# A change to a kernel

A Trainium2 kernel in raw Bass. Each change is traced through the code before it is run; then its result is given, and at the end why.

## The inputs

From the reference program:

~~~python
D_MODEL = 1024
BATCH = 1
SEQ = 512
DEPTH = 1
HEAD_DIM = 64
N_ATTN_HEADS = 8
N_KV_GROUPS = 2
HEADS_PER_GROUP = N_ATTN_HEADS // N_KV_GROUPS
ATTN_WIDTH = N_ATTN_HEADS * HEAD_DIM
CONV_WIDTH = D_MODEL - ATTN_WIDTH
KV_WIDTH = N_KV_GROUPS * HEAD_DIM
N_BRANCH = 3
CMP_BLOCK = 32
CMP_STRIDE = 16
CMP_HIDDEN = 4 * HEAD_DIM
SEL_BLOCK = 64
SEL_TOPK = 16
WINDOW = 512
Q_BLOCK = 128
CONV_K = 3
D_FF = 4 * D_MODEL
IN_WIDTH = ATTN_WIDTH + 6 * KV_WIDTH + N_BRANCH * N_ATTN_HEADS + 3 * CONV_WIDTH
EPS = 1e-6
NEG = -1e30
FORCE_BONUS = 1e4
CHUNK = 64
N_MOD = 6
M_HEADS = 4
M_QK_DIM = 128
M_V_DIM = 256
M_QK_WIDTH = M_HEADS * M_QK_DIM
M_V_WIDTH = M_HEADS * M_V_DIM
CONV_WIDTH_2 = 4
A_HEADS = 8
Q_LORA = 384
KV_LORA = 256
QK_NOPE = 128
QK_ROPE = 64
V_HEAD = 128
A_V_WIDTH = A_HEADS * V_HEAD
ROPE_THETA = 10000.0
N_BRANCHES = 2
IN_SIZES = (M_QK_WIDTH, M_QK_WIDTH, M_V_WIDTH, M_V_WIDTH, M_HEADS, M_HEADS,
            Q_LORA, KV_LORA, QK_ROPE, N_BRANCHES * D_MODEL)
def setup_inputs(seed=0):
    out = dict(first_inputs(seed))
    for name, value in second_inputs(seed + 1).items():
        if name != "x":
            out[name + "_2"] = value
    return out
def setup_inputs(seed=0):
    import zlib
    import numpy as np
    out = dict(_drawn_inputs(seed))
    spreads = {}
    factors = {'g_q': 7.37,
     'g_k': 8.0,
     'b_cmp1': 8.0,
     'b_cmp2': 7.417,
     'g_out': 3.832,
     'g_ffn_norm': 3.667,
     'mod_b_2': 4.92,
     'norm1_g_2': 8.0,
     'conv_w_2': 2.841,
     'conv_b_2': 200.0,
     'igate_b_2': 200.0,
     'fgate_b_2': 7.639,
     'q_norm_g_2': 8.0,
     'kv_norm_g_2': 8.0,
     'w_uq_2': 4.741,
     'norm2_g_2': 7.352,
     'b_group_2': 7.872,
     'b_router_2': 26.764,
     'final_norm_g_2': 21.048}
    for name, (base, spread) in spreads.items():
        noise = np.random.default_rng([zlib.crc32(name.encode()), seed]).standard_normal(out[name].shape)
        drawn = base * np.exp(spread * noise) if base else spread * noise
        out[name] = __import__('jax').numpy.asarray(drawn.astype(out[name].dtype))
    for name, factor in factors.items():
        out[name] = (out[name] * factor).astype(out[name].dtype)
    return out
~~~

## The kernel

This version passes the check below. Parts that the changes do not touch are left out, as marked.

~~~python
from contextlib import ExitStack
import concourse.bass as bass
import numpy as np
from concourse import mybir
F32 = mybir.dt.float32
F32R = mybir.dt.float32r
I32 = mybir.dt.int32
ALU = mybir.AluOpType
ACT = mybir.ActivationFunctionType
AX = mybir.AxisListType
P = 128
T = 512
D = 1024
NT = T // P
KT = D // P
PC = 256
PIECE = KT * PC
# ... lines 18 to 29 left out
def ffn_pieces():
    return [(n, r, j) for r in range(FQ) for n in ("up", "down") for j in range(4)]
MOD_PIECES = 24
MH = 4
MV = 256
AH = 8
NE = 32
# ... lines 37 to 45 stand in the diff
    return ([("qk", j) for j in range(4)] + [("om", j) for j in range(4)] + [("vm", j) for j in range(4)]
            + [("c3", j) for j in range(3)]
            + [(n, j) for j in range(4) for n in ("gm", "bm")]
            + [("qn", 0), ("qn", 1), ("qr",), ("va",), ("kn",)]
            + [(n, j) for j in range(4) for n in ("ga", "ba")]
            + [("wout", j) for j in range(4)])
# ... lines 52 to 60 left out
def columns(fields):
    at, out = 0, {}
    for name, n in fields:
        out[name] = (at, at + n)
        at += n
    out["_"] = (0, at)
    return out
PAR = columns([("g_mix", 8), ("g_ffn", 8), ("g_out", 8), ("g_q", 1), ("g_k", 3), ("b_cmp1", 4), ("pe", 32),
# ... lines 69 to 74 stand in the diff
CON = columns([("ident", P), ("tri", P), ("one", 1), ("mhalf", 1)])
BIAS = columns([("alibi", NH * T), ("cmpb", NT * NH * 32), ("cmpm", NT * 32)])
def plan_groups():
# ... lines 78 to 143 left out
GRING = 3
# ... lines 145 to 175 left out
def build(nc, x, wp, par_d, con_d, smw_d, bias_d, par2_d, smw2_d, tab2_d, tab3_d, wexp, out):
    with ExitStack() as ctx:
        def sb(name, n, dt=F32):
            return ctx.enter_context(nc.sbuf_tensor(name, [P, n], dt))
        sems = {}
        def S(name):
            if name not in sems:
                sems[name] = ctx.enter_context(nc.semaphore(name))
            return sems[name]
        X = sb("X", NT * D)
        raw = sb("raw", 2 * PIECE)
        par = sb("par", PAR["_"][1])
        con = sb("con", CON["_"][1])
        smh, sml = sb("smh", SMW2["_"][1], F32R), sb("sml", SMW2["_"][1], F32R)
        st = sb("st", 384)
        arena = sb("arena", 18560)
        with ExitStack() as dense:
            def part(name, n, dt=F32R):
                return dense.enter_context(nc.sbuf_tensor(name, [P, n], dt))
# ... lines 195 to 202 stand in the diff
        Xv = X[:, :].rearrange("p (t n) -> p t n", t=NT)
        def AR(a, n):
            return arena[:, a:a + n]
        def cols(t, table, name):
            a, b = table[name]
            return t[:, a:b]
        ident = cols(con, CON, "ident")
        one = cols(con, CON, "one")
# ... lines 211 to 235 left out
        SP = AR(16512, 1024).rearrange("p (r n) -> p r n", r=2)
# ... lines 237 to 311 left out
        va = Xv
        Ch, Cl = Yhv, Ylv
        tga = AR(16384, 1024).rearrange("p (r n) -> p r n", r=2)
        tba = AR(15360, 1024).rearrange("p (r n) -> p r n", r=2)
        g1row = AR(4096, 1024)
        wtmp = AR(5120, 1024).rearrange("p (r n) -> p r n", r=2)
# ... lines 318 to 329 stand in the diff
            return AR(at[0] - n, n)
        def v3(n):
            return AT(NT * n).rearrange("p (t n) -> p t n", t=NT)
        Lg, gsh, gex, okey = v3(36), v3(4), v3(4), v3(4)
        oh_g, insh, key8, oh1, oh2, d2 = v3(4), v3(8), v3(8), v3(8), v3(8), v3(8)
        gmx, gsum, pg, km, m1, m2, e2, w1c, w2c = (AT(NT) for _ in range(9))
        slots = AT(8)
        ing4 = AT(NT * 32)
        A1, A2, Aa, Sl, Tmp = v3(32), v3(32), v3(32), v3(32), v3(32)
        cntc, nbc, pend = AT(1), AT(1), AT(1)
# ... lines 340 to 360 stand in the diff
        G = [ctx.enter_context(nc.psum_tensor(f"G{i}", [P, 512], F32)) for i in range(GRING)]
        SA = [ctx.enter_context(nc.psum_tensor(f"SA{i}", [P, 512], F32)) for i in range(2)]
        PB = [ctx.enter_context(nc.psum_tensor(f"PB{i}", [P, 512], F32)) for i in range(2)]
# ... lines 364 to 366 left out
        def wait_group(eng, what, i):
            eng.wait_ge(S("group_filled"), GIDX[what, i] + 1)
            return G[GIDX[what, i] % GRING]
        def free_group(ins, what, i):
            ins.then_inc(S("bank_freed_" + GROUPS[GIDX[what, i]][2]), 1)
        def wait_freed(eng, what, i):
            e, n = freed_count(GIDX[what, i])
            eng.wait_ge(S("bank_freed_" + e), n)
# ... lines 375 to 385 left out
        def wait_raw(eng, p):
            slot, loaded, count = raw_slot(p)
            eng.wait_ge(loaded, 16 * count)
# ... lines 389 to 391 left out
        aunits = [(q, h) for q in range(NT) for h in range(AH)]
        M0, A0 = len(units), len(units) + len(munits)
        MSCALE = 0.25 * 128 ** -0.5
        ASCALE = 192 ** -0.5
# ... lines 396 to 408 stand in the diff
            sp.dma_start(par[:, :], par_d).then_inc(S("par_loaded"), 16)
            sp.dma_start(smw, smw_d).then_inc(S("smw_loaded"), 16)
# ... lines 411 to 417 stand in the diff
                        wait_group(sp, "wo", 0)
                    if p[1] >= 2:
# ... lines 420 to 431 stand in the diff
                    sp.wait_ge(S("rows_normed"), 3 * NT)
                    sp.dma_start(x_spill, X[:, :]).then_inc(S("x_spilled"), 16)
                if p == ("vm", 0):
# ... lines 435 to 445 left out
                if p == ("wout", 0):
                    sp.wait_ge(S("values_summed"), A0 + len(aunits))
                    sp.dma_start(X[:, :], x_spill).then_inc(S("x_back"), 16)
                if n == 1:
# ... lines 450 to 471 stand in the diff
            sp.wait_ge(S("stored"), 16 * NT)
        @block.gpsimd
        def _(pool):
            c = [0]
            def own(ins):
                c[0] += 1
                ins.then_inc(S("pool_step"), 1)
                pool.wait_ge(S("pool_step"), c[0])
            def low(p):
                s = SPL[p]
                pool.wait_ge(S("high_split"), s + 1)
                pool.tensor_tensor(wl[:, split_slot(s)], wait_raw(pool, p), wh[:, split_slot(s)].bitcast(F32),
                                   ALU.subtract).then_inc(S("low_split"), 1)
# ... lines 485 to 491 left out
            rstd_of(rstd, ms, ss, NT, D).then_inc(S("rstd_x"), 1)
            pool.wait_ge(S("smh_done"), 1)
            pool.tensor_tensor(sml[:, 0:SMW["_"][1]], smw, smh[:, 0:SMW["_"][1]].bitcast(F32), ALU.subtract).then_inc(S("sml_done"), 1)
# ... lines 495 to 499 left out
            for j in range(2):
# ... lines 501 to 503 left out
                pool.tensor_tensor(rq, mq, mhalf.unsqueeze(2).to_broadcast([P, NT, 4]), ALU.pow).then_inc(S("rstd_q"), 1)
# ... lines 505 to 508 left out
            pool.tensor_tensor(rsk[0:32, :], msk[0:32, :], mhalf[0:32, :].to_broadcast([32, 2]), ALU.pow).then_inc(S("rstd_kc"), 1)
# ... lines 510 to 519 left out
            rstd_of(rstd, ms, ss, NT, D).then_inc(S("rstd_x"), 1)
# ... lines 521 to 525 left out
            rstd_of(rstd2, ms2, ss2, NT, D).then_inc(S("rstd_x"), 1)
            pool.wait_ge(S("smh_done"), 2)
            pool.tensor_tensor(sml[:, :], smw2, smh[:, :].bitcast(F32), ALU.subtract).then_inc(S("sml_done"), 1)
# ... lines 529 to 535 left out
            pool.tensor_tensor(rsc, msc, mhalf.to_broadcast([P, 8]), ALU.pow).then_inc(S("rstd_c"), 1)
            for p in sp_list[NC3 + 1:]:
                low(p)
            pool.wait_ge(S("ss_x"), 4)
# ... lines 540 to 564 stand in the diff
                        .then_inc(S(f"picked{t}"), 16)
            for t in range(NT):
                pool.wait_ge(S("ss_f"), t + 1)
                own(pool.tensor_scalar(msf[:, t:t + 1], ssf[:, t:t + 1], 1.0 / D, EPS, ALU.mult, ALU.add))
                pool.tensor_tensor(rsf[:, t:t + 1], msf[:, t:t + 1], mhalf, ALU.pow).then_inc(S("rstd_f"), 1)
        @block.scalar
        def _(act):
            c = [0]
            def own(ins):
                c[0] += 1
                ins.then_inc(S("act_step"), 1)
                act.wait_ge(S("act_step"), c[0])
            sp_list = split_pieces()
            def high(s):
# ... lines 579 to 582 left out
                act.activation(wh[:, split_slot(s)], wait_raw(act, sp_list[s]), ACT.Copy).then_inc(S("high_split"), 1)
# ... lines 584 to 591 left out
            def norm_rows(n, dst, factor):
                act.wait_ge(S("rstd_x"), n + 1)
                for t in (1, 2):
                    act.activation(dst[:, t, :], Xv[:, t, :], ACT.Copy, scale=factor[:, t:t + 1]).then_inc(S("rows_normed"), 1)
            def transposed_high(what, n, dst, scale):
                for f in range(n):
                    b = wait_group(act, what, f)
                    act.activation(dst[:, f, :], b[:, :], ACT.Copy, scale=scale[:, f:f + 1]).then_inc(S(what + "_high"), 1)
            squares(0, hraw, ss, None)
            act.wait_ge(S("par_loaded"), 16)
            act.activation(cond_t, cols(par, PAR, "c"), ACT.Tanh, scale=0.5).then_inc(S("cond_tanh"), 1)
            norm_rows(0, hraw, rstd)
            act.wait_ge(S("smw_loaded"), 16)
            act.activation(smh[:, 0:SMW["_"][1]], smw, ACT.Copy).then_inc(S("smh_done"), 1)
# ... lines 606 to 780 left out
            for f in range(5):
                b = wait_group(act, "cT2", f)
                act.activation(Ch[:, f, :], b[:, :], ACT.Copy, scale=cols(par, PAR2, "g_cq")[:, f:f + 1] if f < 3 else cols(par, PAR2, "g_ckv")[:, f - 3:f - 2]).then_inc(S("cT2_high"), 1)
# ... lines 784 to 801 left out
            def aunit(u):
                q, h = aunits[u]
                nk = (q + 1) * P
                act.wait_ge(S("score_biased"), A0 + u + 1)
                act.activation(SP3[:, u % 2, 0:nk], SP3[:, u % 2, 0:nk], ACT.Exp, scale=-1.0, bias=nmax2[:, u % 2:u % 2 + 1],
                               accum_out=rsum2[:, (q % 2) * 8 + h:(q % 2) * 8 + h + 1]).then_inc(S("probs_ready"), 1)
            for t in range(len(aunits) + 4):
                if t < len(aunits):
                    aunit(t)
                if t >= 11 and (t - 11) % 8 == 0:
                    q = (t - 11) // 8
                    for i in range(2):
                        b = wait_group(act, "yaT", 2 * q + i)
                        act.activation(Yhv[:, 4 * i:4 * i + 4, q * P:(q + 1) * P], b[:, :].rearrange("p (f n) -> p f n", f=4), ACT.Copy).then_inc(S("yaT_high"), 1)
            for j in range(4):
                high(s)
                s += 1
                for f in range(2):
                    i = 2 * j + f
                    b = wait_group(act, "ga", i)
# ... lines 822 to 826 left out
            for f in range(KT):
                act.wait_ge(S("merged_done"), f + 1)
                act.activation(Hhv[:, f, :], merged[:, f, :], ACT.Copy).then_inc(S("merged_high"), 1)
# ... lines 830 to 836 left out
            for i in range(2):
                b = wait_group(act, "g2r", i)
                r = slice(BS * i, BS * i + BS)
                free_group(act.activation(g2row[r, :], b[r, :], ACT.Copy, scale=0.5), "g2r", i)
            norm_rows(3, hraw3, rstd2)
            for f in range(KT):
                b = wait_group(act, "h3", f)
                act.activation(Hhv[:, f, :], b[:, :], ACT.Identity, scale=aff2[:, f:f + 1], bias=modv[:, 3, f:f + 1]).then_inc(S("h3_high"), 1)
            act.wait_ge(S("group_shifted"), 1)
# ... lines 846 to 861 stand in the diff
                        act.sem_inc(S(f"y_stored{u}"), 32)
            for t in range(NT):
                act.wait_ge(S("x_final"), t + 1)
                act.activation(r12[:, t, 0, :], Xv[:, t, :], ACT.Square, accum_out=ssf[:, t:t + 1]).then_inc(S("ss_f"), 1)
        @block.vector
        def _(dve):
            c = [0]
            def own(ins):
                c[0] += 1
                ins.then_inc(S("dve_step"), 1)
                dve.wait_ge(S("dve_step"), c[0])
# ... lines 873 to 880 left out
            def norm_rows(n, dst, factor):
                dve.wait_ge(S("rstd_x"), n + 1)
                for t in (0, 3):
                    dve.tensor_scalar(dst[:, t, :], Xv[:, t, :], factor[:, t:t + 1], None, ALU.mult).then_inc(S("rows_normed"), 1)
# ... lines 885 to 903 left out
            dve.tensor_reduce(ssqk[:, 0:16].rearrange("p (c o) -> p c o", o=1), AR(14464, 1024).rearrange("p (c d) -> p c d", d=HD), AX.X, ALU.add).then_inc(S("ss_k"), 1)
            dve.wait_ge(S("ss_k"), 1)
            pe = cols(par, PAR, "pe").rearrange("p (c b a) -> p c b a", c=2, b=2)
            for c4 in range(4):
                b = wait_group(dve, "cT", c4)
                for half in range(2):
                    r = slice(64 * half, 64 * half + 64)
                    for a in range(2):
                        src = b[r, 16 * a:16 * a + 496].rearrange("p (i s) -> p s i", s=16)[:, half:16:2, :]
# ... lines 913 to 940 left out
            for i in range(4):
                b = wait_group(dve, "cmp1", i)
                half = cpre[:, (i // 2) * 256:(i // 2 + 1) * 256]
# ... lines 944 to 1347 left out
            for j in range(4):
                for tp in range(2):
                    i = 2 * j + tp
                    b = wait_group(dve, "wout", i)
# ... lines 1352 to 1355 left out
                    free_group(dve.tensor_tensor(xs, xs, w, ALU.add), "wout", i)
            square_last(hraw3, ss2, "wout", 7)
            norm_rows(3, hraw3, rstd2)
            dve.wait_ge(S("tab3_loaded"), 16)
            ftmp3 = xgT.rearrange("p u k n -> p u (k n)")
            for f in range(KT):
                b = wait_group(dve, "h3", f)
                dve.wait_ge(S("h3_high"), f + 1)
                own(dve.tensor_scalar(ftmp3[:, f % 2, :], b[:, :], aff2[:, f:f + 1], modv[:, 3, f:f + 1], ALU.mult, ALU.add))
                free_group(dve.tensor_tensor(Hlv[:, f, :], ftmp3[:, f % 2, :], Hhv[:, f, :].bitcast(F32), ALU.subtract), "h3", f)
# ... lines 1366 to 1373 left out
            wait_freed(dve, "h3", KT - 1)
            b = wait_group(dve, "gr", 0)
            free_group(dve.tensor_copy(gr_rows, b[0:36, :]), "gr", 0)
# ... lines 1377 to 1381 left out
            dve.tensor_tensor(gsh, Lg[:, :, 0:4], bc(gmx, 4), ALU.subtract).then_inc(S("group_shifted"), 1)
# ... lines 1383 to 1391 left out
            dve.tensor_reduce(m2.unsqueeze(2), d2, AX.X, ALU.max).then_inc(S("second_ready"), 1)
# ... lines 1393 to 1406 left out
            own(dve.tensor_tensor(w1c, pg, gsum, ALU.mult))
            own(dve.tensor_tensor(w2c, w1c, e2, ALU.mult))
            b = wait_group(dve, "cnt", 0)
# ... lines 1410 to 1429 stand in the diff
                own(dve.tensor_reduce(slots[:, 4 * k:4 * k + 4].unsqueeze(2), Tmp, AX.X, ALU.add))
            own(dve.tensor_copy(dst_i[:, :], slots))
            own(dve.tensor_scalar(dst_ri[:, :], dst_i[:, :], BS - 1, None, ALU.bitwise_and))
            own(dve.tensor_copy(dst_r, dst_ri[:, :]))
            own(dve.tensor_tensor(dst_b, slots, dst_r, ALU.subtract))
            iota_b = cols(tab3, TAB3, "iota_b").unsqueeze(1).to_broadcast([P, 8, NBLK + 2])
            own(dve.tensor_tensor(block_tok, iota_b, dst_b.unsqueeze(2).to_broadcast([P, 8, NBLK + 2]), ALU.is_equal))
            own(dve.tensor_tensor(block_tok, block_tok, cols(tab3, TAB3, "tok").unsqueeze(2).to_broadcast([P, 8, NBLK + 2]), ALU.mult))
# ... lines 1438 to 1470 stand in the diff
                dve.scalar_tensor_tensor(Xv[:, t, :], r12[:, t, 1, :], w2c[:, t:t + 1], Xv[:, t, :], ALU.mult, ALU.add).then_inc(S("x_final"), 1)
                if t:
                    final(t - 1)
            final(NT - 1)
        @block.tensor
        def _(pe):
# ... lines 1477 to 1485 left out
            def filled(ins):
                ins.then_inc(S("group_filled"), 1)
# ... lines 1488 to 1496 left out
            def rows(what, p, act=None, kts=range(KT), names=None, ready=None):
                h, l = act or (Hhv, Hlv)
                a, b = (w.rearrange("p (k n) -> p k n", n=PC) for w in weights(p))
                for tp in range(2):
                    bank = group(what, names[tp] if names else tp)
                    for j in range(2):
                        t = 2 * tp + j
                        for k in kts:
                            if ready is not None and tp == j == 0:
                                pe.wait_ge(S("ffn_sq"), ready + k + 1)
# ... lines 1507 to 1809 left out
            for i in range(8):
                t, half = divmod(i, 2)
# ... lines 1812 to 1823 left out
            def ascores(u):
# ... lines 1825 to 1829 left out
                pe.matmul(SA[u % 2][:, 0:nk], qrT[r, h // 2, q * P:(q + 1) * P], krT[r, 0:nk], start=False, stop=True).then_inc(S("scores_ready"), 1)
            def aturned(u):
                q, h = aunits[u]
                pe.wait_ge(S("probs_ready"), M0 + u + 1)
                pe.wait_ge(S("pt_copied"), A0 + u - 1)
# ... lines 1835 to 1837 left out
            def avalues(u):
                q, h = aunits[u]
                pe.wait_ge(S("pt_copied"), A0 + u + 1)
# ... lines 1841 to 1886 left out
            for t in range(NT):
                for k in range(t + 1):
                    ins = pe.matmul(bank[:, 32 * t:32 * t + 32], tri if k == t else one.to_broadcast([P, P]), Aa[:, k, :], start=k == 0, stop=k == t)
            filled(ins)
            pe.wait_ge(S("nb_ready"), 1)
            bank = group("pstart", 0)
            pe.matmul(bank[:, 0:32], nbc[0:32, :].to_broadcast([32, P]), triex[0:32, :], start=True, stop=True)
# ... lines 1894 to 1945 stand in the diff
def _col(v):
    return v.reshape(-1, P).T
# ... lines 1948 to 1951 left out
def _piece(inp, p):
    k, c = p[0], PC
    w, w2 = inp["w_in"][0], inp["w_in_2"][0]
    first = {"kcvc": 512, "ksvs": 768, "kwvw": 1024}
# ... lines 1956 to 2019 left out
def kernel(**inputs):
# ... lines 2021 to 2026 left out
    tab3 = np.concatenate([_rows(np.arange(32, 0, -1)), _rows(np.arange(NBLK)), _rows(BS * np.arange(8) + 1),
# ... lines 2028 to 2039 left out
    arrays, args = {}, []
    for name, a in laid.items():
        a = np.ascontiguousarray(a)
        arrays[f"in_{name}_dram"] = a
        args.append(nc.dram_tensor(f"in_{name}_dram", a.shape, mybir.dt.from_np(a.dtype), kind="ExternalInput").ap())
# ... lines 2045 to 2048 left out
~~~

## The check

Each version is built for the chip and then run in the instruction-level simulator with its race detector on. The run must end, and the outputs must be finite and agree with the reference within bounds. A version can fail by a data race, a semaphore race, a deadlock, NaN or inf, wrong values, a read of memory that it has not written, or a refusal by the build. The simulator fills memory that was never written with NaN and refuses most reads of bytes that still belong to an earlier tile.

## Change 1, to the kernel above

~~~diff
--- before.py
+++ after.py
@@ -37,9 +37,11 @@
 NEG_ = 4
 EG = NE // NEG_
 BS = 64
-NBLK = 48
-MIN_BLK = 2 * T // BS
+OVER = 16
+NBLK = NE + OVER
+AHEAD = 4
 WE = 3 * PIECE
+NSLOT = 6
 WS = 4
 CQ, CKV = 384, 256
 def mixer_pieces():
@@ -69,6 +71,7 @@
                ("conv_w", 12), ("w_cmp2", 256), ("b_cmp2", 128), ("c", 8), ("mod_b", 48)])
 PAR2 = columns([("g_1", 8), ("g_2", 8), ("conv_w2", 32), ("conv_b2", 8), ("g_cq", 3), ("g_ckv", 2), ("b_if", 8), ("b_gr", 36)])
 TAB3 = columns([("dec", 32), ("iota", NBLK), ("thr", 8), ("tok", 2 * NT), ("iota_r", BS), ("iota_b", NBLK + 2), ("final_g", D)])
+TAB3_N = TAB3["final_g"][0]
 SMW = columns([("gl", KT * 24)])
 SMW2 = columns([("if", KT * 8), ("gr", KT * 36)])
 TAB2 = columns([("cos", NT * 32), ("sin", NT * 32), ("causal", T), ("chunk", T)])
@@ -195,8 +198,9 @@
             wh, wl = part("wh", 2 * PIECE), part("wl", 2 * PIECE)
             Hh, Hl = part("Hh", KT * T), part("Hl", KT * T)
             Yh, Yl = part("Yh", KT * T), part("Yl", KT * T)
-        wgu2, wgu3, wdn2, wdn3 = sb("wgu2", 2 * PIECE), sb("wgu3", 2 * PIECE), sb("wdn2", PIECE), sb("wdn3", PIECE)
-        yb_ = sb("yb", D)
+        gu_w = [sb(f"gu_w{i}", 2 * PIECE) for i in range(2)]
+        dn_h, gu_h, dn_l = sb("dn_h", PIECE), sb("gu_h", 2 * PIECE), sb("dn_l", PIECE)
+        gu_y, dn_y = sb("gu_y", 2 * PIECE), [sb(f"dn_y{i}", PIECE) for i in range(2)]
         smw = arena[:, 0:SMW["_"][1]]
         smw2 = arena[:, 0:SMW2["_"][1]]
         x_spill = nc.dram_tensor("x_spill", (P, NT * D), F32).ap()
@@ -318,12 +322,14 @@
         xn_rows = nc.dram_tensor("xn_rows", (T, D), F32).ap()
         y_rows = nc.dram_tensor("y_rows", (NBLK * BS, D), F32).ap()
         hraw3 = AR(0, 4096).rearrange("p (t n) -> p t n", t=NT)
-        wgu = [AR(0, 2 * PIECE), AR(2 * PIECE, 2 * PIECE), wgu2[:, :], wgu3[:, :]]
-        wdn = [AR(4 * PIECE, PIECE), AR(5 * PIECE, PIECE), wdn2[:, :], wdn3[:, :]]
+        wgu = [AR(3 * PIECE, 2 * PIECE), gu_y[:, :], gu_w[0][:, :], gu_w[1][:, :], AR(PIECE, 2 * PIECE), gu_h[:, :]]
+        wdn = [AR(5 * PIECE, PIECE), dn_y[0][:, :], dn_y[1][:, :], AR(0, PIECE), dn_h[:, :], dn_l[:, :]]
         xgT = AR(12288, 1024).rearrange("p (u k n) -> p u k n", u=2, k=KT)
         g2row = AR(13312, 512)
-        tab3 = AR(14336, TAB3["_"][1])
-        at = [14336 + TAB3["_"][1]]
+        yb = AR(13824, D).rearrange("p (u n) -> p u n", u=2)
+        tab3 = AR(14848, TAB3_N)
+        at = [14848 + TAB3_N]
+        final_g = gu_w[0][:, 0:D]
         def AT(n):
             at[0] += n
             assert at[0] <= 18560
@@ -340,21 +346,21 @@
         nb8 = AT(8)
         triex = AT(32)
         ps64 = AT(32)
-        cmpe = AT(NBLK)
-        bexpf = AT(NBLK)
+        own64 = AT(32)
+        cmpe = AT(OVER)
+        bexpf = AT(OVER)
         dst_r, dst_b = AT(8), AT(8)
         dst_ri = AT(8).bitcast(I32)
         place = AR(12288, 8 * BS).rearrange("p (c n) -> p c n", c=8)
         block_tok = AR(12288 + 8 * BS, 8 * (NBLK + 2)).rearrange("p (c n) -> p c n", c=8)
-        bexp_i = AT(NBLK).bitcast(I32)
-        slot_i = AT(NBLK + 2).bitcast(I32)
+        bexp_i = AT(OVER).bitcast(I32)
+        slot_i = AT(NBLK + AHEAD).bitcast(I32)
         dst_i = AT(8).bitcast(I32)
         idxc = AT(WS).bitcast(I32)
         nblkf = AT(1)
         nblk_i = AT(1).bitcast(I32)
-        tanhg = AT(2 * 128).rearrange("p (u n) -> p u n", u=2)
-        acth = AT(2 * 128).rearrange("p (u n) -> p u n", u=2)
-        yb = yb_[:, :].rearrange("p (u n) -> p u n", u=2)
+        actf = AT(2 * P).rearrange("p (u n) -> p u n", u=2)
+        tanhg, acth = (raw[BS:P, n:n + 512].rearrange("p (u n) -> p u n", u=2) for n in (0, 512))
         xg = raw[:, :].rearrange("p (u n) -> p u n", u=WS)
         r12 = AR(0, 8192).rearrange("p (t k n) -> p t k n", t=NT, k=2)
         ssf, msf, rsf = AT(NT), AT(NT), AT(NT)
@@ -396,13 +402,24 @@
         def bc4(a):
             return a.unsqueeze(3).to_broadcast([P, NT, NEG_, EG])
         XT = [G[0], G[1]]
-        GB, UB = [G[2], SA[0]], [SA[1], PB[0]]
+        GU, AB = [G[2], SA[0]], [SA[1], PB[0]]
         YB = [PB[1], OB]
+        def xg_count(b):
+            return 16 * (b // AHEAD) + 16
+        def slot_count(b):
+            return 16 * (b // NSLOT) + 16
+        def over_slot(v):
+            s = (NE - WS + v) % NSLOT
+            return s, 16 * len(range(s, NE, NSLOT))
         def SPsq(f):
             return AR(10368 + 512 * f, 512) if f < 3 else PTs[:, 0, :]
         block = ctx.enter_context(nc.Block())
         @block.sync
         def _(sp):
+            def expert_gu(b):
+                sp.dma_start(wgu[b % NSLOT], wexp[b, :, 0:2 * PIECE]).then_inc(S(f"gu_loaded{b % NSLOT}"), 16)
+            def expert_dn(b):
+                sp.dma_start(wdn[b % NSLOT], wexp[b, :, 2 * PIECE:WE]).then_inc(S(f"down_loaded{b % NSLOT}"), 16)
             for t in range(NT):
                 sp.dma_start(Xv[:, t:t + 1, :], x.rearrange("(t p) n -> p t n", p=P)[:, t:t + 1, :]).then_inc(S(f"x_loaded{t}"), 16)
             sp.dma_start(con[:, :], con_d).then_inc(S("con_loaded"), 16)
@@ -411,7 +428,7 @@
             for n, p in enumerate(ORDER):
                 if p == ("bg", 0):
                     sp.wait_ge(S("bias_loaded"), 16)
-                    for k in range(MIN_BLK * BS, NBLK * BS, T):
+                    for k in range(NE * BS, NBLK * BS, T):
                         sp.dma_start(y_rows[k:k + T, :].rearrange("(t p) n -> p t n", p=P), AR(0, 4096).rearrange("p (t n) -> p t n", t=NT)).then_inc(S("rows_filled"), 16)
                 if p[0] == "mod":
                     if p[1] == 0:
@@ -420,12 +437,17 @@
                         sp.wait_ge(S("mod_summed"), p[1] - 1)
                 elif SPL[p] >= 2:
                     sp.wait_ge(S("low_split"), SPL[p] - 1)
+                if p == ("ga", 2):
+                    sp.wait_ge(S("scores_ready"), A0 + len(aunits))
+                    sp.wait_ge(S("score_biased"), A0 + len(aunits))
+                    expert_gu(0)
+                    expert_dn(0)
                 slot, loaded, _ = raw_slot(p)
                 sp.dma_start(slot, wp[n]).then_inc(loaded, 16)
                 if p == ("qk", 0):
                     wait_freed(sp, "mod", MOD_PIECES - 1)
                     wait_group(sp, "down", 0)
-                    sp.wait_ge(S("rows_filled"), 16 * (NBLK - MIN_BLK) * BS // T)
+                    sp.wait_ge(S("rows_filled"), 16 * OVER * BS // T)
                     sp.dma_start(par[:, 0:PAR2["_"][1]], par2_d).then_inc(S("par2_loaded"), 16)
                     sp.dma_start(smw2, smw2_d).then_inc(S("smw2_loaded"), 16)
                 if p == ("om", 0):
@@ -450,22 +472,44 @@
                     sp.wait_ge(S("sml_done"), 1)
                     sp.dma_start(AR(0, BIAS["_"][1]), bias_d).then_inc(S("bias_loaded"), 16)
             wait_freed(sp, "ba", 7)
-            sp.dma_start(tab3, tab3_d).then_inc(S("tab3_loaded"), 16)
+            sp.dma_start(tab3, tab3_d[:, 0:TAB3_N]).then_inc(S("tab3_loaded"), 16)
+            expert_gu(1)
+            expert_dn(1)
+            expert_dn(2)
+            wait_group(sp, "wout", 7)
+            expert_gu(2)
+            expert_gu(3)
             sp.wait_ge(S("rows_normed"), 4 * NT)
             sp.dma_start(xn_rows.rearrange("(t p) n -> p t n", p=P), hraw3).then_inc(S("xn_stored"), 16)
             sp.wait_ge(S("xn_stored"), 16)
+            wait_group(sp, "h3", KT - 1)
+            wait_freed(sp, "wout", 7)
+            expert_gu(4)
+            expert_dn(3)
+            wait_group(sp, "gr", 0)
+            expert_dn(4)
+            expert_gu(5)
+            expert_dn(5)
+            for b in range(NE - NSLOT):
+                sp.wait_ge(S("up_ready"), b + 1)
+                expert_gu(b + NSLOT)
+                sp.wait_ge(S("y_ready"), b + 1)
+                expert_dn(b + NSLOT)
             sp.wait_ge(S("bexp_ready"), 1)
-            blocks = sp.value_load(nblk_i[0:1, :], min_val=0, max_val=NBLK)
-            with sp.Fori(0, NBLK // WS) as i:
+            blocks = sp.value_load(nblk_i[0:1, :], min_val=0, max_val=OVER)
+            with sp.Fori(0, OVER // WS) as i:
                 for v in range(WS):
                     with sp.If(WS * i + v < blocks):
                         e = sp.value_load(bexp_i[0:1, bass.ds(WS * i + v, 1)], min_val=0, max_val=NE - 1)
-                        sp.wait_ge(S("up_ready"), WS * i + v + 1)
-                        sp.dma_start(wgu[v].rearrange("p (o n) -> p o n", o=1),
-                                     wexp[bass.ds(e, 1), :, 0:2 * PIECE].rearrange("o p n -> p o n")).then_inc(S(f"gu_loaded{v}"), 16)
-                        sp.wait_ge(S("y_ready"), WS * i + v + 1)
-                        sp.dma_start(wdn[v].rearrange("p (o n) -> p o n", o=1),
-                                     wexp[bass.ds(e, 1), :, 2 * PIECE:WE].rearrange("o p n -> p o n")).then_inc(S(f"down_loaded{v}"), 16)
+                        s, _ = over_slot(v)
+                        sp.wait_ge(S("up_ready"), NE - WS + WS * i + v + 1)
+                        sp.dma_start(wgu[s].rearrange("p (o n) -> p o n", o=1),
+                                     wexp[bass.ds(e, 1), :, 0:2 * PIECE].rearrange("o p n -> p o n")).then_inc(S(f"gu_loaded{s}"), 16)
+                        sp.wait_ge(S("y_ready"), NE - WS + WS * i + v + 1)
+                        sp.dma_start(wdn[s].rearrange("p (o n) -> p o n", o=1),
+                                     wexp[bass.ds(e, 1), :, 2 * PIECE:WE].rearrange("o p n -> p o n")).then_inc(S(f"down_loaded{s}"), 16)
+            sp.wait_ge(S("y_ready"), NE)
+            sp.dma_start(final_g, tab3_d[:, TAB3_N:TAB3_N + D]).then_inc(S("final_g_loaded"), 16)
             for t in range(NT):
                 sp.wait_ge(S("out_ready"), t + 1)
                 sp.dma_start(out[t * P:(t + 1) * P, :], Xv[:, t, :]).then_inc(S("stored"), 16)
@@ -540,25 +584,26 @@
             pool.wait_ge(S("ss_last"), 4)
             rstd_of(rstd2, ms2, ss2, NT, D).then_inc(S("rstd_x"), 1)
             pool.wait_ge(S("slot_idx_ready"), 1)
+            pool.wait_ge(S("xn_stored"), 16)
+            for b in range(NE + AHEAD):
+                if b >= AHEAD:
+                    pool.wait_ge(S("xt_ready"), b - AHEAD + 1)
+                pool.indirect_dma_start(xg[0:BS, b % AHEAD, :], None, xn_rows, bass.IndirectOffsetOnAxis(ap=slot_i[0:BS, b:b + 1], axis=0))\
+                    .then_inc(S(f"xg_loaded{b % AHEAD}"), 16)
             pool.wait_ge(S("bexp_ready"), 1)
-            pool.wait_ge(S("xn_stored"), 16)
-            blocks = pool.value_load(nblk_i[0:1, :], min_val=0, max_val=NBLK)
-            def gather(b, u, turn):
-                if turn is not None:
-                    pool.wait_ge(S("xt_ready"), turn)
-                pool.tensor_copy(idxc[0:BS, u:u + 1], slot_i[0:BS, bass.ds(b, 1)]).then_inc(S("idx_ready"), 1)
-                pool.wait_ge(S("idx_ready"), b + 1)
-                pool.sem_inc(S("gather_turn"), 1)
-                pool.indirect_dma_start(xg[0:BS, u, :], None, xn_rows, bass.IndirectOffsetOnAxis(ap=idxc[0:BS, u:u + 1], axis=0))                    .then_inc(S(f"xg_loaded{u}"), 16)
-            gather(0, 0, None)
-            gather(1, 1, None)
-            with pool.Fori(0, NBLK // WS) as i:
+            blocks = pool.value_load(nblk_i[0:1, :], min_val=0, max_val=OVER)
+            with pool.Fori(0, OVER // WS) as i:
                 for v in range(WS):
                     with pool.If(WS * i + v < blocks):
-                        b, u = WS * i + v, v % 2
-                        gather(b + 2, (v + 2) % WS, b + 3)
+                        b = NE + WS * i + v
+                        pool.wait_ge(S("xt_ready"), b + 1)
+                        pool.tensor_copy(idxc[0:BS, v:v + 1], slot_i[0:BS, bass.ds(b + AHEAD, 1)]).then_inc(S("idx_ready"), 1)
+                        pool.wait_ge(S("idx_ready"), WS * i + v + 1)
+                        pool.sem_inc(S("gather_turn"), 1)
+                        pool.indirect_dma_start(xg[0:BS, v, :], None, xn_rows, bass.IndirectOffsetOnAxis(ap=idxc[0:BS, v:v + 1], axis=0))\
+                            .then_inc(S(f"xg_loaded{v}"), 16)
             for u in range(2):
-                pool.wait_ge(S(f"y_stored{u}"), 32 * (NBLK // 2) + 32)
+                pool.wait_ge(S(f"y_stored{u}"), 32 * (NBLK // 2))
             for t in range(NT):
                 for k in range(2):
                     pool.indirect_dma_start(r12[:, t, k, :], None, y_rows, bass.IndirectOffsetOnAxis(ap=dst_i[:, 4 * k + t:4 * k + t + 1], axis=0))\
@@ -846,16 +891,40 @@
             act.activation(gex, gsh, ACT.Exp).then_inc(S("group_exp"), 1)
             act.wait_ge(S("second_ready"), 1)
             act.activation(e2, m2, ACT.Exp).then_inc(S("second_exp"), 1)
+            def turned_copy(b):
+                act.wait_ge(S("act_turned"), b + 1)
+                if b >= 2:
+                    act.wait_ge(S("y_ready"), b - 1)
+                act.activation(actf[:, b % 2, :], AB[b % 2][:, 0:2 * BS], ACT.Copy).then_inc(S("act_copied"), 1)
+            def store(b):
+                act.wait_ge(S("y_copied"), b + 1)
+                for half in range(2):
+                    act.dma_start(y_rows[b * BS:(b + 1) * BS, half * 512:(half + 1) * 512], yb[BS * half:BS * half + BS, b % 2, :]).then_inc(S(f"y_stored{b % 2}"), 16)
+            for b in range(NE):
+                if b >= 1:
+                    turned_copy(b - 1)
+                act.wait_ge(S("up_ready"), b + 1)
+                if b >= 2:
+                    act.wait_ge(S("tanh_free"), b - 1)
+                act.activation(tanhg[:, b % 2, :], GU[b % 2][0:BS, 0:256], ACT.Tanh, scale=0.5).then_inc(S("tanh_ready"), 1)
+                if b >= 2:
+                    store(b - 2)
+            turned_copy(NE - 1)
+            for b in (NE - 2, NE - 1):
+                store(b)
             act.wait_ge(S("bexp_ready"), 1)
-            blocks = act.value_load(nblk_i[0:1, :], min_val=0, max_val=NBLK)
-            with act.Fori(0, NBLK // WS) as i:
+            blocks = act.value_load(nblk_i[0:1, :], min_val=0, max_val=OVER)
+            with act.Fori(0, OVER // WS) as i:
                 for v in range(WS):
-                    b, u = WS * i + v, v % 2
-                    with act.If(b < blocks):
-                        act.wait_ge(S("gate_ready"), b + 1)
-                        act.wait_ge(S("tanh_free"), b + 3)
-                        act.activation(tanhg[:, u, :], GB[u][:, 0:128], ACT.Tanh, scale=0.5).then_inc(S("tanh_ready"), 1)
-                        act.wait_ge(S("y_copied"), b + 5)
+                    b, u = NE + WS * i + v, v % 2
+                    with act.If(WS * i + v < blocks):
+                        act.wait_ge(S("up_ready"), b + 1)
+                        act.wait_ge(S("tanh_free"), b - 1)
+                        act.activation(tanhg[:, u, :], GU[u][0:BS, 0:256], ACT.Tanh, scale=0.5).then_inc(S("tanh_ready"), 1)
+                        act.wait_ge(S("act_turned"), b + 1)
+                        act.wait_ge(S("y_ready"), b - 1)
+                        act.activation(actf[:, u, :], AB[u][:, 0:2 * BS], ACT.Copy).then_inc(S("act_copied"), 1)
+                        act.wait_ge(S("y_copied"), b + 1)
                         for half in range(2):
                             act.dma_start(y_rows[bass.ds(b * BS, BS), half * 512:(half + 1) * 512], yb[BS * half:BS * half + BS, u, :]).then_inc(S(f"y_stored{u}"), 16)
                     with act.Else():
@@ -1410,20 +1479,24 @@
             free_group(dve.tensor_copy(cntc[0:32, :], b[0:32, 0:1]), "cnt", 0)
             wait_freed(dve, "cnt", 0)
             own(dve.tensor_scalar(nb8[0:32, :], cols(tab3, TAB3, "thr")[0:32, :], cntc[0:32, :], None, ALU.is_le))
-            dve.tensor_reduce(nbc[0:32, :], nb8[0:32, :], AX.X, ALU.add).then_inc(S("nb_ready"), 1)
+            dve.tensor_reduce(nbc[0:32, :], nb8[0:32, 1:8], AX.X, ALU.add).then_inc(S("nb_ready"), 1)
             b = wait_group(dve, "rank", 0)
             free_group(dve.tensor_tensor(Sl, b[:, 0:128].rearrange("p (t n) -> p t n", t=NT), Aa, ALU.subtract), "rank", 0)
             b = wait_group(dve, "pstart", 0)
-            own(dve.tensor_scalar(ps64, b[:, 0:32], float(BS), None, ALU.mult))
+            own(dve.tensor_scalar(ps64, b[:, 0:32], float(BS), float((NE - 1) * BS), ALU.mult, ALU.add))
             own(dve.tensor_copy(nblkf, b[:, 33:34]))
             free_group(dve.tensor_copy(pend[0:32, :], b[0:32, 32:33]), "pstart", 0)
             wait_freed(dve, "pstart", 0)
-            dve.tensor_scalar(cmpe[0:32, :], cols(tab3, TAB3, "iota")[0:32, :], pend[0:32, :], None, ALU.is_ge).then_inc(S("ended_ready"), 1)
+            dve.tensor_scalar(cmpe[0:32, :], cols(tab3, TAB3, "iota")[0:32, 0:OVER], pend[0:32, :], None, ALU.is_ge).then_inc(S("ended_ready"), 1)
             b = wait_group(dve, "bexp", 0)
-            free_group(dve.tensor_scalar(bexpf, b[:, 0:NBLK], float(NE - 1), None, ALU.min), "bexp", 0)
+            free_group(dve.tensor_scalar(bexpf, b[:, 0:OVER], float(NE - 1), None, ALU.min), "bexp", 0)
             wait_freed(dve, "bexp", 0)
             own(dve.tensor_copy(nblk_i, nblkf))
             dve.tensor_copy(bexp_i[:, :], bexpf).then_inc(S("bexp_ready"), 1)
+            own(dve.tensor_tensor(own64, cols(tab3, TAB3, "iota_b")[:, 0:NE], ps64, ALU.subtract))
+            own(dve.tensor_scalar(Tmp, Sl, float(BS), None, ALU.is_lt))
+            own(dve.tensor_tensor(Tmp, Tmp, own64.unsqueeze(1).to_broadcast([P, NT, 32]), ALU.mult))
+            own(dve.tensor_tensor(Sl, Sl, Tmp, ALU.add))
             own(dve.tensor_tensor(Sl, Sl, ps64.unsqueeze(1).to_broadcast([P, NT, 32]), ALU.add))
             for A, k in ((A1, 0), (A2, 1)):
                 own(dve.tensor_tensor(Tmp, A, Sl, ALU.mult))
@@ -1438,33 +1511,51 @@
             dve.tensor_tensor(place, cols(tab3, TAB3, "iota_r").unsqueeze(1).to_broadcast([P, 8, BS]),
                               dst_r.unsqueeze(2).to_broadcast([P, 8, BS]), ALU.is_equal).then_inc(S("places_ready"), 1)
             b = wait_group(dve, "slots", 0)
-            dve.tensor_copy(slot_i[0:BS, :], b[0:BS, 0:NBLK + 2]).then_inc(S("slot_idx_ready"), 1)
+            own(dve.memset(slot_i[0:BS, NBLK + 2:NBLK + AHEAD].bitcast(F32), 0.0))
+            dve.tensor_copy(slot_i[0:BS, 0:NBLK + 2], b[0:BS, 0:NBLK + 2]).then_inc(S("slot_idx_ready"), 1)
             a2b = aff2.unsqueeze(2).to_broadcast([P, KT, BS])
             s2b = modv[:, 3, :].unsqueeze(2).to_broadcast([P, KT, BS])
             def scale_shift(b, u):
-                dve.wait_ge(S("xt_ready"), b + 5)
+                dve.wait_ge(S("xt_ready"), b + 1)
                 dve.tensor_tensor(xgT[:, u, :, :], XT[u][:, :].rearrange("p (k n) -> p k n", k=KT), a2b, ALU.mult).then_inc(S("xt_scaled"), 1)
                 dve.wait_ge(S("xt_scaled"), b + 1)
                 dve.tensor_tensor(xgT[:, u, :, :], xgT[:, u, :, :], s2b, ALU.add).then_inc(S("xgT_ready"), 1)
-            blocks = dve.value_load(nblk_i[0:1, :], min_val=0, max_val=NBLK)
-            scale_shift(0, 0)
-            with dve.Fori(0, NBLK // WS) as i:
+            def gated(b, u):
+                dve.wait_ge(S("tanh_ready"), b + 1)
+                dve.scalar_tensor_tensor(acth[:, u, :], tanhg[:, u, :], 1.0, GU[u][0:BS, 0:256], ALU.add, ALU.mult).then_inc(S("tanh_free"), 1)
+                dve.wait_ge(S("tanh_free"), b + 1)
+                dve.tensor_tensor(acth[:, u, :], acth[:, u, :], GU[u][BS:2 * BS, 0:256], ALU.mult).then_inc(S("act_whole"), 1)
+            def row_out(b):
+                dve.wait_ge(S("y_ready"), b + 1)
+                if b >= 2:
+                    dve.wait_ge(S(f"y_stored{b % 2}"), 32 * (b // 2))
+                dve.tensor_tensor(yb[:, b % 2, :], YB[b % 2][:, :], g2row, ALU.mult).then_inc(S("y_copied"), 1)
+            for b in range(2):
+                scale_shift(b, b)
+            for b in range(NE):
+                if b >= 2:
+                    dve.wait_ge(S("act_turned"), b - 1)
+                gated(b, b % 2)
+                scale_shift(b + 2, b % 2)
+                if b >= 1:
+                    row_out(b - 1)
+            row_out(NE - 1)
+            dve.wait_ge(S("bexp_ready"), 1)
+            blocks = dve.value_load(nblk_i[0:1, :], min_val=0, max_val=OVER)
+            with dve.Fori(0, OVER // WS) as i:
                 for v in range(WS):
-                    b, u = WS * i + v, v % 2
-                    with dve.If(b < blocks):
-                        dve.wait_ge(S("tanh_ready"), b + 1)
-                        dve.wait_ge(S("y_ready"), b + 3)
-                        dve.scalar_tensor_tensor(acth[:, u, :], tanhg[:, u, :], 1.0, GB[u][:, 0:128], ALU.add, ALU.mult).then_inc(S("tanh_free"), 1)
-                        dve.wait_ge(S("tanh_free"), b + 5)
-                        dve.wait_ge(S("up_ready"), b + 5)
-                        dve.tensor_tensor(acth[:, u, :], acth[:, u, :], UB[u][:, 0:128], ALU.mult).then_inc(S("act_whole"), 1)
-                        scale_shift(b + 1, 1 - u)
-                        dve.wait_ge(S("y_ready"), b + 5)
-                        dve.wait_ge(S(f"y_stored{u}"), 64 * i + 32 * (v // 2) + 32)
+                    b, u = NE + WS * i + v, v % 2
+                    with dve.If(WS * i + v < blocks):
+                        dve.wait_ge(S("act_turned"), b - 1)
+                        gated(b, u)
+                        scale_shift(b + 2, u)
+                        dve.wait_ge(S("y_ready"), b + 1)
+                        dve.wait_ge(S(f"y_stored{u}"), 32 * (NE // 2) + 64 * i + 32 * (v // 2))
                         dve.tensor_tensor(yb[:, u, :], YB[u][:, :], g2row, ALU.mult).then_inc(S("y_copied"), 1)
+            dve.wait_ge(S("final_g_loaded"), 16)
             def final(t):
                 dve.wait_ge(S("rstd_f"), t + 1)
-                dve.scalar_tensor_tensor(Xv[:, t, :], Xv[:, t, :], rsf[:, t:t + 1], cols(tab3, TAB3, "final_g"), ALU.mult, ALU.mult).then_inc(S("out_ready"), 1)
+                dve.scalar_tensor_tensor(Xv[:, t, :], Xv[:, t, :], rsf[:, t:t + 1], final_g, ALU.mult, ALU.mult).then_inc(S("out_ready"), 1)
             for t in range(NT):
                 dve.wait_ge(S(f"picked{t}"), 32)
                 own(dve.scalar_tensor_tensor(Xv[:, t, :], r12[:, t, 0, :], w1c[:, t:t + 1], Xv[:, t, :], ALU.mult, ALU.add))
@@ -1894,52 +1985,90 @@
             pe.matmul(bank[0:32, 32:33], tri[0:32, 0:32], nbc[0:32, :], start=True, stop=True)
             ins = pe.matmul(bank[:, 33:34], one[0:32, :].to_broadcast([32, P]), nbc[0:32, :], start=True, stop=True)
             filled(ins)
-            pe.sem_inc(S("up_ready"), 1)
             pe.wait_ge(S("ended_ready"), 1)
             bank = group("bexp", 0)
-            filled(pe.matmul(bank[:, 0:NBLK], one[0:32, :].to_broadcast([32, P]), cmpe[0:32, :], start=True, stop=True))
+            filled(pe.matmul(bank[:, 0:OVER], one[0:32, :].to_broadcast([32, P]), cmpe[0:32, :], start=True, stop=True))
             pe.wait_ge(S("places_ready"), 1)
             bank = group("slots", 0)
             for c in range(8):
                 ins = pe.matmul(bank[0:BS, 0:NBLK + 2], place[:, c, :], block_tok[:, c, :], start=c == 0, stop=c == 7)
             filled(ins)
             pe.wait_ge(S("slot_idx_ready"), 1)
-            for n in ("xt_ready", "y_ready", "tanh_free", "y_copied"):
-                pe.sem_inc(S(n), 4)
-            for u in range(2):
-                pe.sem_inc(S(f"y_stored{u}"), 32)
-            def rows_transposed(b, u, v, loaded):
-                pe.wait_ge(S(f"xg_loaded{v}"), loaded)
+            def gate_up(b, u, s):
+                wg = wgu[s].rearrange("p (j k n) -> p j k n", j=2, k=KT)
+                for k in range(KT):
+                    for j in range(2):
+                        ins = pe.matmul(GU[u][BS * j:BS * j + BS, 0:256], xgT[:, u, k, :], wg[:, j, k, :], start=k == 0, stop=k == KT - 1)
+                ins.then_inc(S("up_ready"), 1)
+            def down(b, u, s):
+                wd = wdn[s].rearrange("p (k n) -> p k n", k=2)
+                for k in range(2):
+                    for half in range(2):
+                        ins = pe.matmul(YB[u][BS * half:BS * half + BS, :], actf[:, u, k * BS:(k + 1) * BS], wd[:, k, half * 512:(half + 1) * 512],
+                                        start=k == 0, stop=k == 1)
+                ins.then_inc(S("y_ready"), 1)
+            def rows_turned(u, v, first):
                 for k in range(KT):
                     args = XT[u][:, k * BS:(k + 1) * BS], xg[0:BS, v, k * P:(k + 1) * P], ident[0:BS, 0:BS]
-                    ins = pe.transpose(*args) if k else pe.matmul(*args, start=True, stop=True)
+                    ins = first(*args) if k == 0 else pe.transpose(*args)
                 ins.then_inc(S("xt_ready"), 1)
+            def act_turned(u, first):
+                for f in range(2):
+                    args = AB[u][:, f * BS:(f + 1) * BS], acth[:, u, f * P:(f + 1) * P], ident[BS:P, BS:P]
+                    ins = first(*args) if f == 0 else pe.transpose(*args)
+                ins.then_inc(S("act_turned"), 1)
+            def turn_and_down(b):
+                pe.wait_ge(S("act_whole"), b + 1)
+                if b >= 2:
+                    pe.wait_ge(S("act_copied"), b - 1)
+                act_turned(b % 2, pe.transpose)
+                if b + 3 < NE + 2:
+                    rows_of(b + 3)
+                pe.wait_ge(S(f"down_loaded{b % NSLOT}"), slot_count(b))
+                pe.wait_ge(S("act_copied"), b + 1)
+                if b >= 2:
+                    pe.wait_ge(S("y_copied"), b - 1)
+                down(b, b % 2, b % NSLOT)
+            def rows_of(b):
+                pe.wait_ge(S(f"xg_loaded{b % AHEAD}"), xg_count(b))
+                if b >= 2:
+                    pe.wait_ge(S("xgT_ready"), b - 1)
+                rows_turned(b % 2, b % AHEAD, pe.transpose)
+            def turned_by_matmul(out, src, idn):
+                return pe.matmul(out, src, idn, start=True, stop=True)
+            rows_of(0)
+            rows_of(1)
+            for b in range(NE):
+                pe.wait_ge(S("xgT_ready"), b + 1)
+                pe.wait_ge(S(f"gu_loaded{b % NSLOT}"), slot_count(b))
+                if b >= 2:
+                    pe.wait_ge(S("act_whole"), b - 1)
+                gate_up(b, b % 2, b % NSLOT)
+                if b == 0:
+                    rows_of(2)
+                else:
+                    turn_and_down(b - 1)
+            turn_and_down(NE - 1)
             pe.wait_ge(S("bexp_ready"), 1)
-            blocks = pe.value_load(nblk_i[0:1, :], min_val=0, max_val=NBLK)
-            rows_transposed(0, 0, 0, 16)
-            pe.sem_inc(S("up_ready"), 3)
-            with pe.Fori(0, NBLK // WS) as i:
+            blocks = pe.value_load(nblk_i[0:1, :], min_val=0, max_val=OVER)
+            with pe.Fori(0, OVER // WS) as i:
                 for v in range(WS):
-                    b, u = WS * i + v, v % 2
-                    with pe.If(b < blocks):
-                        wg = wgu[v].rearrange("p (j k n) -> p j k n", j=2, k=KT)
-                        wd = wdn[v].rearrange("p (k n) -> p k n", k=2)
+                    b, u = NE + WS * i + v, v % 2
+                    with pe.If(WS * i + v < blocks):
+                        s, before = over_slot(v)
                         pe.wait_ge(S("xgT_ready"), b + 1)
-                        pe.wait_ge(S(f"gu_loaded{v}"), 16 * i + 16)
-                        for j, bank, ready in ((0, GB[u], "gate_ready"), (1, UB[u], "up_ready")):
-                            for f in range(2):
-                                for k in range(KT):
-                                    ins = pe.matmul(bank[:, f * BS:(f + 1) * BS], wg[:, j, k, f * P:(f + 1) * P], xgT[:, u, k, :], start=k == 0, stop=k == KT - 1)
-                            ins.then_inc(S(ready), 1)
-                        rows_transposed(b + 1, 1 - u, (v + 1) % WS, 16 * i + 16 * ((v + 1) // WS) + 16)
-                        pe.wait_ge(S(f"down_loaded{v}"), 16 * i + 16)
+                        pe.wait_ge(S(f"gu_loaded{s}"), before + 16 * i + 16)
+                        pe.wait_ge(S("act_whole"), b - 1)
+                        gate_up(b, u, s)
+                        pe.wait_ge(S(f"xg_loaded{(v + 2) % WS}"), xg_count(NE) + 16 * i + 16 * ((v + 2) // WS))
+                        rows_turned(u, (v + 2) % WS, turned_by_matmul)
                         pe.wait_ge(S("act_whole"), b + 1)
-                        pe.wait_ge(S("y_copied"), b + 3)
-                        for k in range(2):
-                            for half in range(2):
-                                ins = pe.matmul(YB[u][BS * half:BS * half + BS, :], acth[:, u, k * BS:(k + 1) * BS], wd[:, k, half * 512:(half + 1) * 512],
-                                                start=k == 0, stop=k == 1)
-                        ins.then_inc(S("y_ready"), 1)
+                        pe.wait_ge(S("act_copied"), b - 1)
+                        act_turned(u, turned_by_matmul)
+                        pe.wait_ge(S(f"down_loaded{s}"), before + 16 * i + 16)
+                        pe.wait_ge(S("act_copied"), b + 1)
+                        pe.wait_ge(S("y_copied"), b - 1)
+                        down(b, u, s)
 def _kxn(w):
     k, n = w.shape
     return w.reshape(k // P, P, n).transpose(1, 0, 2).reshape(P, -1)
~~~

### Trace

1. Hunks in order.
   - Constants: `OVER = 16`, `NBLK = NE + OVER` (48 as before), `AHEAD = 4`, `NSLOT = 6`, `TAB3_N`.
   - Buffers after `dense`: 12 PIECE of weight slots. `yb` moves to arena 13824, `tab3` to 14848, and `final_g` onto `gu_w[0]`.
   - AT list: adds `own64` and `actf`, shrinks `cmpe`, `bexpf` and `bexp_i`. `tanhg` and `acth` move to `raw[64:128]`.
   - Banks: `GU`, `AB`, `YB`. Helpers: `xg_count`, `slot_count`, `over_slot`.
   - sync: early static expert loads, over loop, `final_g_loaded`.
   - gpsimd: 36 static gathers, then the over loop.
   - scalar, vector, tensor: 32 static blocks, then up to 16 over blocks. Credits by `pe.sem_inc` are removed.
   - vector: slot arithmetic gives each expert block e plus overflow.

2. Does the space hold? PIECE is 2048 floats. The `dense` tensors are six of 4096 floats, 12 PIECE. The new ones are 4+1+2+1+2+2 = 12 PIECE, so no growth past `dense`. In allocation order they lie on: `gu_w` on wh and wl, `dn_h` on the first half of Hh, `gu_h` across Hh/Hl, `dn_l` at the end of Hl, `gu_y` on Yh, `dn_y` on Yl. `TAB3_N` = 32+48+8+8+64+50 = 210, so AT starts at 15058. Its terms add to 1693, ending at 16751, under the assertion `at[0] <= 18560`.

3. Are the early loads over live bytes?
   - `expert_gu(1)`, `expert_dn(1)`, `expert_dn(2)` hit Yh/Yl after `wait_freed(sp, "ba", 7)`; the last "ba" group was filled by PE by then.
   - `expert_gu(2)` and `expert_gu(3)` hit wh/wl after `wait_group(sp, "wout", 7)`, the last use in `ORDER`.
   - `expert_gu(4)` (2048..6144) and `expert_dn(3)` (0..2048) hit `hraw3`, `g1row`, `wtmp`. `xn_stored`, "h3" filled and "wout" freed close all three.
   - Slots 4 and 5 on Hh/Hl follow `wait_group(sp, "gr", 0)`.

4. `expert_gu(0)` and `expert_dn(0)` write arena 6144..12288 at `("ga", 2)`, after all attention scores and biases. What else lives there is in left-out lines (237 to 311). The visible neighbours, `g1row` 4096..5120, `wtmp` 5120..6144, `tba` 15360.. and `tga` 16384.., lie outside. Where `merged`, `PTs` and `gr_rows` lie is not printed; this remains open. As for a cycle, no printed score line needs piece ("ga", 2).

5. Slot arithmetic. `thr` is 1, 65, ..., 449. `nb8[0:32, 1:8]` sums to ceil(c/64)-1 for c of at least 1, and 0 for c = 0. With 1024 assignments the sum is below 16, so at most 15 over blocks. `ps64` = 64*pst + 1984. Rank 64 gives 64+1984+64*pst = 2048+64*pst, the first over row. Rank below 64: `own64` cancels `ps64` and leaves 64e + rank. `iota_b` is compared with multiples of 64, so it must be 64*n. `Tmp`, `own64` and `Sl` are each ordered by `own`. `bexp` counts experts with `pend` at most b, right for over block b.

6. Gathers. Slot b%4; `slot_i` columns 0..49 from PSUM, 50..51 by `memset`, and the largest index b+4 is 51 at b=47. For b of 4 or more, `xt_ready` at b-3 says block b-4 was read. `rows_of` covers 0..33, so `xt_ready` is 34 after the static part; gather 35 needs 32. Over v=0: PE waits slot 2 at 144, and static gathers 2, 6, ..., 34 are nine, 144. At v=2, slot 0 needs 160: nine static plus the pool's v=0 gather of column 36. Block 34+2 = 36 matches. `idxc` column v is rewritten only after the slot's gather was consumed.

7. Weights. `slot_count(31)` = 16*5+16 = 96 for slot 1, loaded 1, 7, ..., 31: six loads. `over_slot(0)` = (4, 80), five loads 4..28, and PE waits 96. The refill waits `up_ready` 29 and `y_ready` 29, which are block 28, the last user. At i=1, v=0 the wait is 33, block 32, again slot 4. v=1, 2, 3 use slots 5, 0, 1 with blocks 29, 30, 31. `final_g` covers slot 2, whose last user is block 26; `y_ready` of 32 closes it, and over blocks never use slot 2.

8. Static trips.
   - b=0: `gate_up(0)`, `rows_of(2)` (needs `xgT_ready` 1). Act makes tanh 0, DVE gates 0 and shifts 2.
   - b=1: `gate_up(1)`, then `act_turned(0)`, `rows_of(3)`, and `down(0)` waits `act_copied` 1. Act's `turned_copy(0)` comes before tanh 1 and needs only that turn. DVE b=1 shifts 3, whose `rows_of(3)` precedes `down(0)`, then `row_out(0)`.
   - b=2: act runs `turned_copy(1)`, tanh 2, `store(0)`. `row_out(2)` runs in DVE trip 3 and waits `y_stored0` 32; `store(0)` gives two times 16.
   - b=31: DVE shifts 33, needing `xt_ready` 34, given in `turn_and_down(30)`; PE then does `turn_and_down(31)` and act copies and stores 30, 31. No cycle appears.

9. Buffer reuse at block b. `gate_up` waits `act_whole` b-1 for `GU`; `act_turned` waits `act_copied` b-1 for `AB`; `down` waits `y_copied` b-1 for `YB`; `rows_of` waits `xgT_ready` b-1 for `XT`. `tanhg` waits `tanh_free`, `acth` waits `act_turned` b-1, `actf` waits `y_ready` b-1. Act's and DVE's reads of one `GU` bank are ordered by `tanh_ready`. Each pair sits in different banks among the eight.

10. Accumulation: `gate_up` interleaves j=0 on partitions 0..63 and j=1 on 64..127 of one bank, each with its own `start`. The Trainium skill's PSUM page says clearing goes by bank and 32-partition quadrant, so neither clears the other. `AB` and `XT` never accumulate.

11. Operand legality. `tanhg` is written at partition 64 from PSUM partition 0. `acth` takes one SBUF and one PSUM input, and the skill's PSUM page allows one PSUM tensor input; the VectorE page's quadrant rule compares SBUF inputs. The turn uses `ident[BS:P, BS:P]`, a diagonal block on the same partitions as `acth`. `xg` uses `raw` partitions 0..63, so no overlap with `tanhg`.

12. Over blocks and end. At b=32 DVE waits `y_stored0` 512 = 16 stores of 32. Taken or not, each over block adds 32 through the DMAs or `Else`, so 512+256 = 768 = `32 * (NBLK // 2)`. Only the full count meets the pool's wait; `r12` is then filled after every weight slot was read. `rows_filled`: two DMAs, 32, and the wait is 16*16*64/512... 16*1024/512 = 32.

13. Weighing: no printed line gives a fault. The riskiest accesses are `expert_gu(0)` and `expert_dn(0)` into arena 6144..12288; `scores_ready` and `score_biased` cover the query, key and bias reads, but the map of that region is not printed. Of the wholly printed accesses, the riskiest is slot 4 over `hraw3`, closed by `wait_group(sp, "h3", KT - 1)`. The forecast is a pass, with a data race in the unseen arena map as the main alternative.

Verdict before the run: it passes the check (chance of passing: 77 in 100).

### Result

The version passed the check. It also gave the right result on a Trainium2 chip.

## Why change 1 passed

A near version failed with a data race:

~~~text
RaceCondition: Single-core race (core 0)
WRITE(arena) without proper synchronization with prior op WRITE(arena) that updates gu_loaded0 to 96, but this WRITE only waited on gu_loaded0 >= 80. Both are SDMA packets (numbered per (queue, engine) ring, over the whole run, in the order their producers registered them): prior is packets on HWDGE queue of SP (qSPDynamicHW) engines 0,1,2,3,4,5,6,7,8,9,10,11,12,13,14,15 (#194 on engine 0); current is packets on HWDGE queue of SP (qSPDynamicHW) engines 0,1,2,3,4,5,6,7,8,9,10,11,12,13,14,15 (#198 on engine 0): same ring (engine 0), but no packet from #194 up to (not including) #198 carries DMB  [cut]
[cut]
~~~

From that version to this one:

~~~diff
--- before.py
+++ after.py
@@ -410,5 +410,5 @@
             return 16 * (b // NSLOT) + 16
         def over_slot(v):
-            s = (NE + WS + v) % NSLOT
+            s = (NE - WS + v) % NSLOT
             return s, 16 * len(range(s, NE, NSLOT))
         def SPsq(f):
@@ -600,4 +600,5 @@
                         pool.tensor_copy(idxc[0:BS, v:v + 1], slot_i[0:BS, bass.ds(b + AHEAD, 1)]).then_inc(S("idx_ready"), 1)
                         pool.wait_ge(S("idx_ready"), WS * i + v + 1)
+                        pool.sem_inc(S("gather_turn"), 1)
                         pool.indirect_dma_start(xg[0:BS, v, :], None, xn_rows, bass.IndirectOffsetOnAxis(ap=idxc[0:BS, v:v + 1], axis=0))\
                             .then_inc(S(f"xg_loaded{v}"), 16)
~~~

The easiest place to break was the handover of a weight slot from static blocks to overflow blocks. Sync refills a slot after waiting `up_ready` and `y_ready` at `NE - WS + WS * i + v + 1`. At i=0, v=0 that is 29, which proves only that block 28 is finished.

`s = (NE - WS + v) % NSLOT` turns v=0..3 into slots 4, 5, 0, 1. These are the slots of blocks 28, 29, 30 and 31, the blocks those waits cover. At i=1, v=0 the wait is 33, covering block 32, which used the same slot.

The near version had `(NE + WS + v) % NSLOT`, so v=0 took slot 0. Its last static user is block 30, whose load brings `gu_loaded0` to 96. A wait for block 28 reaches back only to block 24's load in that slot, 80. The message gives those two values and names `arena`, where `wgu[0]` lies; it does not print the block numbers, so that pair is likely.

The other line that differs, `pool.sem_inc(S("gather_turn"), 1)`, touches no weight slot, and no printed line waits on `gather_turn`.

Both loads sit on the SP queue, on the rings of the same 16 engines. The message adds that no packet from the first load up to the second carries a DMB, and the Trainium skill's DMA page states that, even within one queue of one SDMA engine, an earlier descriptor is not guaranteed to have finished writing when a later one completes. The near version on a chip: not run.

The trace in hindsight. The forecast was right. Step 7 decided it: it matched slots 4, 5, 0, 1 to blocks 28 to 31 and the refill waits to those blocks, the point where the near version raced. Step 4 is false in one point, given below. Recounted: `TAB3_N` 210, list end 16751, `gu_loaded1` 96, `over_slot(0)` = (4, 80), gather count 160, `y_stored` 768, all as stated.

Step 4 said that what else lives in arena 6144..12288 is in left-out lines, and step 13 repeated that the map is not printed. Two tenants are printed: `SPsq(f)` for f below 3 takes 10368..11904, under `expert_dn(0)`, and `r12` takes 0..8192. Step 12 covers `r12`; the trace did not check `SPsq`, whose uses are in left-out lines. Any further tenants are not printed; the pass reports no race there in the simulator. Step 5 inferred that `iota_b` holds 64*n, since that line is left out; the right values agree with it.

To carry over. When a rotating buffer passes from an unrolled loop to a dynamic loop with another period, compute for each first refill which slot it overwrites, find that slot's last user, and check that the refill's wait counts that very user as finished.
